# A change to a kernel

A Trainium2 kernel in raw Bass. Each change is traced through the code before it is run; then its result is given, and at the end why.

## The inputs

From the reference program:

~~~python
D_MODEL = 1024
BATCH = 1
SEQ = 256
DEPTH = 2
CHUNK = 64
Q_BLOCK = 128
HEAD_DIM = 64
MEM_LEN = 256
MEM_HEADS = 4
MEM_W = MEM_HEADS * HEAD_DIM
MIX_W = D_MODEL
BR_W = MIX_W - MEM_W
A_HEADS = BR_W // HEAD_DIM
B_HEADS = BR_W // (2 * HEAD_DIM)
LORA_W = 64
LORA_A = 64
N_A = DEPTH // 2
N_B = DEPTH - N_A
A_SHIFT = 3 * BR_W + LORA_W + LORA_A
A_IN = A_SHIFT + BR_W + 2 * MEM_W
B_IN = 2 * BR_W + 2 * MEM_W
NORM_EPS = 1e-6
LNX_EPS = 64e-5
DEPTH_2 = 1
N_META = 16
D_FF = 2816
RET_HEADS = 4
RET_DK = 256
RET_DV = 512
RET_CHUNK = 128
ATT_HEADS = 8
ATT_DH = 128
IDX_HEADS = 8
IDX_DH = 64
TOPK_MAX = 256
DSA_QBLOCK = 32
ROPE_THETA = 10000.0
EPS = 1e-6
RET_QK = RET_HEADS * RET_DK
RET_V = RET_HEADS * RET_DV
ATT_W = ATT_HEADS * ATT_DH
IDX_Q = IDX_HEADS * IDX_DH
IN_SPLITS = (RET_QK, RET_QK, RET_V, RET_V, ATT_W, ATT_W, ATT_W, IDX_Q, IDX_DH, IDX_HEADS, D_MODEL, D_MODEL)
D_IN = sum(IN_SPLITS)
_drawn_inputs = setup_inputs
def setup_inputs(seed=0):
    out = dict(first_inputs(seed))
    for name, value in second_inputs(seed + 1).items():
        if name != "x":
            out[name + "_2"] = value
    return out
def setup_inputs(seed=0):
    import zlib
    import numpy as np
    out = dict(_drawn_inputs(seed))
    spreads = {}
    factors = {'mem_norm': 7.294,
     'b_lam_q1': 2.758,
     'b_lam_k1': 4.443,
     'ffn1_norm_2': 8.0,
     'mix_norm_2': 5.692,
     'ffn2_norm_2': 21.468,
     'final_norm_2': 8.295}
    for name, (base, spread) in spreads.items():
        noise = np.random.default_rng([zlib.crc32(name.encode()), seed]).standard_normal(out[name].shape)
        drawn = base * np.exp(spread * noise) if base else spread * noise
        out[name] = __import__('jax').numpy.asarray(drawn.astype(out[name].dtype))
    for name, factor in factors.items():
        out[name] = (out[name] * factor).astype(out[name].dtype)
    return out
~~~

## The kernel

This version passes the check below. Parts that the changes do not touch are left out, as marked.

~~~python
import math
from contextlib import ExitStack
import numpy as np
import concourse.bass as bass
from concourse import mybir
P = 128
D = 1024
KT = D // P
S = 256
N_META = 16
T = S + N_META
MEM = 256
BR = 768
BT = BR // P
HD = 64
MW = 256
MT = MW // P
MEM_HEADS = 4
# ... lines 19 to 28 left out
CH = 128
DECAY_C = math.exp(-0.5)
MID = DECAY_C * CH / 2
# ... lines 32 to 50 left out
BLK = 32
# ... lines 52 to 55 left out
def weight_order():
# ... lines 57 to 61 left out
    ffn = lambda n: [(f"ffn{n}_{g}", p, KT) for p in range(FT) for g in ("gate", "up")] \
# ... lines 63 to 77 left out
COL, NCOL = {}, 0
for _name, _n in VECTORS:
    COL[_name] = NCOL
# ... lines 81 to 87 stand in the diff
    at, out = 0, {}
    for name, n in tables:
        out[name] = (at, n)
# ... lines 91 to 93 left out
OFF_R, W_R = offsets(TABLES_R)
OFF_B, W_B = offsets(TABLES_B)
def alibi_slopes(n):
    c = 2 ** int(math.floor(math.log2(n)))
# ... lines 98 to 106 left out
def const_tables():
    i = np.arange(P)
    r, c = i[:, None], i[None, :]
    a = {"ident": (r == c) * 1.0, "ones_d": np.full((P, P), 1.0 / D), "blk": (r // HD == c // HD) * 1.0,
         "blkm": (r // HD == c // HD) / HD, "ones": np.ones((P, P)), "ones128": np.full((P, P), 1.0 / P),
         "ones512": np.full((P, P), 1.0 / RET_DV), "mid": np.array([[MID, -MID]] * P)}
    t = np.concatenate([r, 128 + r, 128 + r], 1)
    key = np.arange(384)[None, :]
    key = np.where(key < 128, key, key - 128)
# ... lines 116 to 124 stand in the diff
    co, si = rope_tables(128)
    b["acos"], b["asin"] = np.concatenate([co, co]), np.concatenate([-si, si])
    co, si = rope_tables(64)
    b["icos"], b["isin"] = np.concatenate([co] * 4), np.concatenate([-si, -si, si, si])
    dec = np.zeros((P, RET_HEADS, KW))
    for h in range(RET_HEADS):
        g = np.log1p(-(2.0 ** (-5.0 - h)))
        for j, (q0, n) in enumerate(KQ):
            diff = (q0 + np.arange(n))[None, :] - (P * j + i)[:, None]
            dec[:, h, KO[j]:KO[j] + n] = np.where(diff >= 0, np.exp(g * np.maximum(diff, 0)), 0.0) / 16.0
# ... lines 135 to 140 left out
    pack = lambda tables, src: np.ascontiguousarray(
        np.concatenate([np.asarray(src[n], np.float32) for n, _ in tables], 1))
    return pack(TABLES_A, a), pack(TABLES_R, m), pack(TABLES_B, b)
# ... lines 144 to 146 left out
        self.sem, self.n, self.at = sem, 0, {}
    def up(self, key):
        self.n += 1
        self.at[key] = self.n
        return self.sem, 1
    def past(self, key):
        return self.sem, self.at.get(key, 0) if Signal.counting else self.at[key]
# ... lines 154 to 156 left out
    def up(self, key):
        return self.whole.up((self.name, key))
    def past(self, key):
        return self.whole.past((self.name, key))
class Lane:
    def __init__(self, engine):
        self.engine, self.met = engine, {}
    def wait_ge(self, sem, value):
        if self.met.get(sem, 0) < value:
            self.met[sem] = value
            self.engine.wait_ge(sem, value)
# ... lines 168 to 179 left out
def skewed(streams):
    live, streams = [], list(streams)
    while live or streams:
        if streams:
            live.append(streams.pop(0))
        for g in list(live):
            try:
                next(g)
            except StopIteration:
                live.remove(g)
# ... lines 190 to 196 left out
def build(nc, xT, memT, metaT, vecs, tab_a, tab_r, tab_b, lora, w, outT):
    with ExitStack() as ctx:
        signals = []
        def sem(name):
            return ctx.enter_context(nc.semaphore(name))
# ... lines 202 to 204 left out
        def steps_of(name, *names):
            whole = signal(name)
            return [Step(whole, n) for n in names]
        def sb(name, shape, scope=ctx, dt=F32):
            return scope.enter_context(nc.sbuf_tensor(name, shape, dt))
        banks = [ctx.enter_context(nc.psum_tensor(f"bank{i}", [P, 512], F32)) for i in range(8)]
# ... lines 211 to 226 left out
        ph = ExitStack()
        tr = sb("tr", [P, W_R], ph)
        zk = sb("zk", [P, BT, S], ph)
        zl = sb("zl", [P, S], ph)
# ... lines 231 to 233 left out
        zr, zv, gate0 = (sb(n, [P, BT, S], ph) for n in ("zr", "zv", "gate"))
        qm0 = sb("qm", [P, MT, MEM], ph)
        gm0 = sb("gm", [P, MT, MEM], ph)
        ed = sb("ed", [P, BT, 2, CH + 1], ph)
        inv = sb("inv", [P, BT, S], ph)
        av_ = sb("av_", [P, BT, S], ph)
        kk = sb("kkh", [P, BT, S], ph)
        lw = sb("lw", [P, BR], ph)
# ... lines 242 to 247 stand in the diff
        inner = ExitStack()
        vtok = sb("vtok", [P, 2, BR], inner)
# ... lines 250 to 254 left out
        ph.close()
        work_flat = work[:, :, :].rearrange("p a b -> p (a b)")
        xt_flat = xt_all[:, :, :].rearrange("p a b -> p (a b)")
        sqr_flat = sqr[:, :, :].rearrange("p a b -> p (a b)")
        tiles8 = lambda buf: buf.rearrange("p (k s) -> p k s", k=KT)
        mem_in, mem_sq = tiles8(work_flat[:, 0:KT * S]), tiles8(work_flat[:, KT * S:2 * KT * S])
        sq_x = tiles8(xt_flat[:, 0:KT * S])
# ... lines 262 to 269 stand in the diff
        kh, kl = sb("kh", [P, KT, S], ph, F32R), sb("kl", [P, KT, S], ph, F32R)
        ysq1 = sb("sq", [P, KT, S], ph)
        kT = sb("kT", [P, BT, S], ph)
        qT = sb("qT", [P, BT, S], ph)
        vt1 = sb("vt", [P, 2, BR], ph)
        rh1 = sb("rh", [P, BT, S], ph)
        gate1 = sb("gate1", [P, BT, S], ph)
        qm1 = sb("qm1", [P, MT, MEM], ph)
        gm1 = sb("gm1", [P, MT, MEM], ph)
        ybuf1 = sb("ybuf1", [P, KT, S], ph)
        mp1 = [sb(f"mp1{i}", [P, 2, MEM], ph) for i in range(3)]
        mpt1 = [sb(f"mpt1{i}", [P, 2, S], ph) for i in range(2)]
        mst1 = [sb(f"mst1{i}", [P, 8], ph) for i in range(4)]
        scb = [sb(f"scb{i}", [P, 2, 384], ph) for i in range(3)]
        ptb = [sb(f"ptb1{i}", [P, 384], ph) for i in range(2)]
        stb = [sb(f"stb{i}", [P, 16], ph) for i in range(4)]
        ph.close()
# ... lines 287 to 290 left out
        for n in (1, 2):
            ph = ExitStack()
# ... lines 293 to 319 left out
        def tabr(name):
            o, n = OFF_R[name]
            return tr[:, o:o + n]
# ... lines 323 to 331 left out
        b4 = lambda a: a.unsqueeze(1).broadcast_to([P, 4, P])
        v4 = lambda a: a.rearrange("p (g n) -> p g n", g=4)
# ... lines 334 to 336 left out
        gn_sq_ = work_flat[:, 0:BT * S].rearrange("p (j n) -> p j n", j=3)
        gn_rs = work_flat[:, BT * S:2 * BT * S].rearrange("p (j n) -> p j n", j=3)
# ... lines 339 to 341 left out
        lanes_flat, blocks_flat = sqr_flat[:, 0:BLK * BLK], sqr_flat[:, BLK * BLK:2 * BLK * BLK]
        lanes = lanes_flat.rearrange("p (r c) -> p r c", r=BLK)
# ... lines 344 to 349 stand in the diff
        def pieces(g):
            p, j = GROUPS[g]
            for q in range(4):
                yield q, 2 * j + q // 2, HD * p, (q % 2) * CH
        MAT = {(0, "ak"): sqr_flat[:, 0:1536], (1, "ak"): work_flat[:, 0:1536], (0, "rb"): work_flat[:, 1536:3072],
               (0, "rk"): work_flat[:, 3072:4608], (1, "rb"): work_flat[:, 4608:6144], (1, "rk"): sqr_flat[:, 0:1536]}
# ... lines 356 to 366 left out
        rs_sum, rs_max, rs_ln, rs = (signal(n) for n in ("rms_sum", "rms_max", "rms_ln", "rms_done"))
# ... lines 368 to 374 left out
        inv_e, ed_e = signal("decay_inv"), signal("decay_exp")
        k_sq = signal("key_sq")
        k_norm, bt, ah = steps_of("keys_by_vector", "norm", "b_tilde", "a_hat")
# ... lines 378 to 386 stand in the diff
        bon_mm, bon = signal("bonus_mm"), signal("bonus")
        mat_mm, mat_d, wmm, wd, umm, ud, ymm, yd, st_mm, st_d = (signal(n) for n in (
            "mat_mm", "mat", "w_mm", "w", "u_mm", "u", "y_mm", "y", "state_mm", "state"))
        ms, mtr, mo = steps_of("mem_att_by_tensor", "s", "turn", "o")
        mexp, mpt = steps_of("mem_att_by_scalar", "exp", "pt")
        mmax, mneg, mrec, mprob, ym = steps_of("mem_att_by_vector", "max", "neg", "rec", "prob", "y")
        qm_d, sg, gated = signal("q_mem"), signal("sigmoid"), signal("silu")
        gn_d, gn_sq = signal("gn_centred"), signal("gn_sq")
        gn_g, gn_w, gn = steps_of("gn_by_vector", "gain", "scaled", "y")
# ... lines 396 to 400 left out
        d_b, d_max, d_neg, d_rec, d_lam, d_mul, d_p, d_r = steps_of(
            "dif_by_vector", "bias", "max", "neg", "rec", "lam", "mul", "p", "r")
        d_s, d_tr, d_o = steps_of("dif_by_tensor", "s", "turn", "o")
        d_exp, d_pt, d_sq = steps_of("dif_by_scalar", "exp", "pt", "sq")
# ... lines 405 to 439 left out
        def schedule():
# ... lines 441 to 489 left out
            late, kept, between = [], [], []
# ... lines 491 to 513 left out
            def fill(n=1):
                for _ in range(n):
                    if between:
                        item = between.pop(0)
                        if callable(item):
                            item()
                            continue
                        name, panel = item
                        src, n_tok, evac = jobs[name](panel)
                        project(name, [panel], src, n_tok, evac, keep=True)
# ... lines 524 to 554 left out
            def memory_head(layer, h):
                ps, pts, sts_ = mem_rings[layer]
                p, f_p = ps.take()
                st, f_st = sts_.take()
                b, freed = bank.take()
                do("mem_a", layer, h, p, f_p, st, f_st, b, freed)
                bank.give(b, (mexp, (layer, h)))
                yield
                pt, f_pt = pts.take()
                b, freed = bank.take()
                do("mem_b", layer, h, p, pt, f_pt, b, freed)
                bank.give(b, (mpt, (layer, h)))
                ps.give(p, (mtr, (layer, h)))
                sts_.give(st, (mprob, (layer, h)))
                yield
                b, freed = bank.take()
                do("mem_c", layer, h, pt, b, freed)
                pts.give(pt, (mo, (layer, h)))
                bank.give(b, (ym, (layer, h)))
# ... lines 574 to 706 left out
            for p in LAYER0_LATE:
                between.append(("a_w_in", p))
                for _ in range(5 if p > 24 else 0):
                    if small_steps:
                        between.append(small_steps.pop(0))
# ... lines 712 to 721 stand in the diff
                        b, freed = bank.take()
                        do("mat", c, kind, p, half, b, freed)
# ... lines 724 to 739 left out
            def invert(g):
                do("tri_1", g)
                for level in (5, 6):
                    b, freed = bank.take()
                    do("tri_y", g, level, b, freed)
                    bank.give(b, (yy_d, (g, level)))
                    yield
                    if level < 6:
                        b, freed = bank.take()
                        do("tri_x", g, level, b, freed)
                        bank.give(b, (xx_d, (g, level)))
                    b, freed = bank.take()
# ... lines 752 to 762 stand in the diff
            fill()
            b, freed = bank.take()
# ... lines 765 to 774 left out
            fill(5)
            settle()
            step_y(1)
            def group_norm(j):
                da, f_a = bank.take()
                do("gn_a", j, da, f_a)
                yield
                b, freed = bank.take()
# ... lines 783 to 789 stand in the diff
            def scaled(which, first_panel):
                def evac(panel, b, n):
# ... lines 792 to 806 left out
            between.extend(LAYER1_BETWEEN)
# ... lines 808 to 1063 left out
        STAT = {
# ... lines 1065 to 1097 left out
        def sync_program(sp):
            on = Lane(sp)
            for kind, *a in steps:
# ... lines 1101 to 1111 left out
                elif kind == "load_rest":
                    sp.dma_start(lw[:, :], lora).then_inc(in_lw, 16)
# ... lines 1114 to 1120 left out
        def gpsimd_program(g):
            on = Lane(g)
            for kind, *a in steps:
                if kind == "mem_sq":
                    on.wait_ge(in_mem, 16)
                    for k in range(KT):
                        g.tensor_tensor(mem_sq[:, k, :], mem_in[:, k, :], mem_in[:, k, :], ALU.mult).then_inc(
                            *sq_p.up(("mem", k)))
                elif kind == "x_norm":
                    on.wait_ge(*rs.past("x0"))
                    for k in range(KT):
                        g.tensor_tensor(sq_x[:, k, :], x1(k), rstd[:, 0:S], ALU.mult).then_inc(*xr.up(k))
# ... lines 1133 to 1139 stand in the diff
                    on.wait_ge(*inv_e.past(i))
                    g.tensor_tensor(av_[:, i, :], av_[:, i, :], inv[:, i, :], ALU.mult).then_inc(*k_ai.up(i))
                    on.wait_ge(*k_norm.past(i))
# ... lines 1143 to 1146 left out
                elif kind == "bonus_a":
# ... lines 1148 to 1155 left out
                    on.wait_ge(*ed_e.past(i))
                    g.tensor_tensor(by_chunk(zr, i), by_chunk(zr, i), ed[:, i, :, 1:CH + 1], ALU.mult).then_inc(
                        *rhat.up(i))
                elif kind == "silu" and a[0] == "gate":
# ... lines 1160 to 1162 left out
                    g.tensor_scalar(zk[:, i, :], zk[:, i, :], col("lnb", i), None, ALU.add).then_inc(*bon_l.up(i))
# ... lines 1164 to 1180 left out
                elif kind == "rope":
                    fam, panel, b, m, t, f_t, s, f_s_, _ = a
                    n_tok = ROPE[fam][3](panel)
                    on.wait_ge(*rp_b.past((fam, panel)))
                    g.tensor_tensor(ROPE[fam][2](panel), tmp2[t][:, 0:n_tok], tmp2[s][:, 0:n_tok], ALU.add).then_inc(
                        *rp.up((fam, panel)))
                elif kind == "ret_rope":
# ... lines 1188 to 1193 left out
                    g.tensor_tensor(dst[:, 2 * h + 1, :], part[2], part[3], ALU.add).then_inc(
                        *rr.up((which, h)))
        def scalar_program(s):
# ... lines 1197 to 1202 left out
            def rsqrt(tag, out, x, add=eps):
                tables(ACT.Ln)
                on.wait_ge(*const_d.past(0))
                on.wait_ge(*rs_sum.past(tag))
                s.activation(out, x, ACT.Ln, bias=add).then_inc(*rs_ln.up(tag))
# ... lines 1208 to 1214 left out
            for kind, *a in steps:
                if kind == "w_hi":
# ... lines 1217 to 1220 left out
                    s.activation(splits[buf][0][:, 0:nk * P], raws[n % N_RAW][:, 0:nk * P], ACT.Copy).then_inc(
                        *w_hi.up(n))
                elif kind == "mem_split":
# ... lines 1224 to 1226 left out
                    for k in range(KT):
                        s.activation((mh1 if layer else mh)[:, k, :], mem_in[:, k, :], ACT.Copy,
                                     scale=col(f"memn{layer}", k)).then_inc(*in_hi.up((f"mem{layer}", k)))
# ... lines 1230 to 1236 left out
                elif kind == "x_split":
                    for k in range(KT):
                        on.wait_ge(*xr.past(k))
                        s.activation(xh[:, k, 0:S], sq_x[:, k, :], ACT.Copy, scale=col("pre0", k)).then_inc(
# ... lines 1241 to 1252 left out
                elif kind == "shift":
# ... lines 1254 to 1256 left out
                    s.activation(zdst(panel), banks[b][:, 0:S], ACT.Copy, scale=keep_mu[:, panel:panel + 1]).then_inc(
# ... lines 1258 to 1274 left out
                elif kind == "decay":
# ... lines 1276 to 1282 left out
                    s.activation(ed[:, i, :, :], ed[:, i, :, :], ACT.Exp, bias=mid[:, 0:1],
                                 scale=-DECAY_C).then_inc(*ed_e.up(i))
# ... lines 1285 to 1306 left out
                elif kind == "qm":
                    j, b, n = a
                    on.wait_ge(*used.past(n))
                    s.activation(qm0[:, j, :], banks[b][:, 0:S], ACT.Copy).then_inc(*qm_d.up(j))
                elif kind == "tri_0":
                    g = a[0]
                    on.wait_ge(*nlt_d.past(g))
                    for r in range(P // BLK):
                        o = slice(r * BLK, (r + 1) * BLK)
                        last = s.activation(blocks[o, 4 * g:4 * g + 4, :], v4(slot(g)[0])[o, :, o], ACT.Copy)
                    last.then_inc(*blk_d.up(g))
# ... lines 1318 to 1327 stand in the diff
                    on.wait_ge(*used.past(STREAM.index(("w_mem1", 3, 0, KT))))
                    s.activation(vtok[:, c, part * 384:(part + 1) * 384], banks[b][:, 0:384], ACT.Copy).then_inc(
                        *vt_d.up((c, part)))
                elif kind == "bk_tok":
                    which, part, b, freed = a
                    on.wait_ge(*bk_mm.past((which, part)))
                    s.activation((btok, ktok)[which][:, part * 384:(part + 1) * 384], banks[b][:, 0:384],
                                 ACT.Copy).then_inc(*bk_d.up((which, part)))
                elif kind == "w":
                    c, p, b, freed = a
                    on.wait_ge(*wmm.past((c, p)))
                    s.activation(wu_w[:, p, :], banks[b][:, 0:BT * HD], ACT.Copy).then_inc(*wd.up((c, p)))
                elif kind == "u":
                    c, p, b, freed = a
                    on.wait_ge(*umm.past((c, p)))
                    s.activation(wu_u[:, p, :], banks[b][:, 0:BT * HD], ACT.Copy, scale=-1.0).then_inc(
                        *ud.up((c, p)))
                elif kind == "y":
                    c, i, b, freed = a
                    on.wait_ge(*ymm.past((c, i)))
                    s.activation(ysb[:, i, c * CH:(c + 1) * CH], banks[b][:, 0:CH], ACT.Copy).then_inc(
                        *yd.up((c, i)))
                elif kind == "mem_a":
                    layer, h, p, f_p, st, f_st, b, freed = a
                    pb, sc = MEMQ[layer][2][p], banks[b][:, :].rearrange("p (t m) -> p t m", t=2)
# ... lines 1353 to 1359 stand in the diff
                                            scale=HD ** -0.5, accum_out=st[:, 4 + t:5 + t])
                    last.then_inc(*mexp.up((layer, h)))
                elif kind == "mem_b":
# ... lines 1363 to 1365 left out
                    s.activation(MEMQ[layer][3][pt][:, :, :], banks[b][:, :].rearrange("p (k q) -> p k q", k=2),
                                 ACT.Copy).then_inc(*mpt.up((layer, h)))
                elif kind == "gn_a":
                    j, b, freed = a
                    on.wait_ge(*gn_d.past(j))
                    on.wait_ge(*ymm.past((1, BT - 1)))
# ... lines 1372 to 1375 left out
                elif kind == "branch0":
                    for j in range(3):
                        on.wait_ge(*gn.past(j))
                        s.activation(xh[:, 2 * j:2 * j + 2, 0:S], pair(ysb, j), ACT.Copy, scale=1.0).then_inc(
                            *in_hi.up(("y0", j)))
                    on.wait_ge(*ym.past((0, MEM_HEADS - 1)))
                    s.activation(xh[:, BT:KT, 0:S], qm0[:, :, :], ACT.Copy, scale=1.0).then_inc(*in_hi.up(("y0", 3)))
                elif kind == "branch":
                    for i in range(BT):
                        on.wait_ge(*branch.past(i))
                        s.activation(xh[:, i, 0:S], rh1[:, i, :], ACT.Copy, scale=1.0).then_inc(*in_hi.up(("y1", i)))
                    for j in range(MT):
                        on.wait_ge(*ym.past((1, 2 * j + 1)))
                        s.activation(xh[:, BT + j, 0:S], qm1[:, j, :], ACT.Copy, scale=1.0).then_inc(
                            *in_hi.up(("y1", BT + j)))
                elif kind == "mo_evac":
                    layer, panel, b, n = a
                    on.wait_ge(*used.past(n))
                    if layer == 0:
                        on.wait_ge(*ymm.past((1, BT - 1)))
# ... lines 1396 to 1400 left out
                elif kind == "mo_split":
# ... lines 1402 to 1405 left out
                    on.wait_ge(*rs_sum.past(f"mo{layer}"))
                    for i in (k, k + 1):
                        s.activation(xh[:, i, 0:T - lo], res[:, i, lo:T], ACT.Copy, scale=col(tag, i)).then_inc(
# ... lines 1409 to 1420 left out
                elif kind == "kv_split":
                    for k in range(KT):
                        on.wait_ge(*in_lo.past(("pre1", k)))
                        s.activation(kh[:, k, :], x1(k), ACT.Copy, scale=col("kvn", k)).then_inc(
# ... lines 1425 to 1440 left out
                elif kind == "dif_t":
# ... lines 1442 to 1444 left out
                    s.activation(ptb[pt][:, :], banks[b][:, 0:384], ACT.Copy).then_inc(*d_pt.up(h))
# ... lines 1446 to 1467 left out
                elif kind == "ffn_up":
                    n, panel, b, m, t, g, u, f_u_ = a
                    on.wait_ge(*f_x.past((n, panel)))
                    s.activation(hid[n][0][:, panel, :], tmp2[t][:, 0:FFN_TOK[n]], ACT.Copy).then_inc(
# ... lines 1472 to 1498 left out
                elif kind == "rg":
# ... lines 1500 to 1505 left out
                    s.activation(yh[:, panel, :], tmp2[t][:, 0:S], ACT.Copy, scale=1.0).then_inc(
# ... lines 1507 to 1522 left out
                elif kind == "att_t":
# ... lines 1524 to 1527 left out
                    s.activation(pr[pt][0:16, 384:PW], banks[bb][0:16, 0:S], ACT.Copy).then_inc(*at_pt.up(h))
                elif kind == "att_o":
# ... lines 1530 to 1532 left out
                    s.activation(xh[:, h, 0:S], banks[b][:, 0:S], ACT.Copy, scale=1.0).then_inc(*in_hi.up(("ya", h)))
                elif kind == "att_out":
# ... lines 1535 to 1537 left out
                    s.activation(yh[:, panel, :], merged[:, panel, :], ACT.Copy, scale=1.0).then_inc(
                        *in_hi.up(("mg", panel)))
        def vector_program(v):
# ... lines 1541 to 1547 left out
            for kind, *a in steps:
# ... lines 1549 to 1555 left out
                elif kind == "constants":
                    v.memset(eps, EPS)
                    v.memset(lnx_eps, LNX_EPS).then_inc(*const_d.up(0))
                    v.memset(ed[:, :, :, 0:1], 0.0).then_inc(*zeroed.up(0))
                    on.wait_ge(in_cols, 16)
                    v.tensor_scalar(keep_mu, cols[:, COL["mu"]:COL["mu"] + Z_TILES], -1.0, 1.0, ALU.mult, ALU.add)
                    v.tensor_scalar(keep_ka, cols[:, COL["ka"]:COL["ka"] + BT], -1.0, 1.0, ALU.mult, ALU.add).then_inc(
                        *kept_d.up(0))
                elif kind == "mem_split":
                    layer, = a
                    hi, lo = (mh1, ml1) if layer else (mh, ml)
                    for k in range(KT):
                        on.wait_ge(*in_hi.past((f"mem{layer}", k)))
# ... lines 1569 to 1571 left out
                elif kind == "km":
                    layer, panel, b, n = a
                    on.wait_ge(*used.past(n))
                    on.wait_ge(*rs.past("mem"))
# ... lines 1576 to 1595 left out
                elif kind == "shift":
# ... lines 1597 to 1599 left out
                    v.scalar_tensor_tensor(dst[:, 1:S], banks[b][:, 0:S - 1], col("mu", panel), dst[:, 1:S], ALU.mult,
                                           ALU.add).then_inc(*z.up(panel))
# ... lines 1602 to 1616 left out
                elif kind == "key_b":
                    i, t, t2, b, freed = a
                    ka = tmp1[t][:, :]
                    on.wait_ge(*rs_sum.past(f"key{i}"))
# ... lines 1621 to 1628 left out
                    on.wait_ge(*ed_e.past(i))
                    v.tensor_tensor(by_chunk(kk, i), by_chunk(kk, i), ed[:, i, :, 0:CH], ALU.mult).then_inc(*ah.up(i))
                elif kind == "tri_0":
                    g, b, freed = a
                    on.wait_ge(*in_hi.past(("mem1", KT - 1)))
                    on.wait_ge(*rs_sum.past("mem"))
                    on.wait_ge(in_tr, 16)
                    on.wait_ge(*nl_mm.past(g))
                    v.tensor_tensor(v4(slot(g)[0]), v4(banks[b][:, :]), b4(tabr("neg_up")), ALU.mult).then_inc(
                        *nlt_d.up(g))
                elif kind == "lane":
                    s, = a
                    n = BLK - 1 - s
                    on.wait_ge(*(ln.past(s - 1) if s > 1 else ln_in.past(0)))
                    prod = lanes_tmp[:, 0:s * n].rearrange("p (r c) -> p r c", r=s)
                    v.tensor_tensor(prod, lanes[:, 0:s, s:s + 1].broadcast_to([P, s, n]),
                                    lanes[:, s:s + 1, s + 1:BLK].broadcast_to([P, s, n]), ALU.mult).then_inc(
                        *ln_m.up(s))
                    on.wait_ge(*ln_m.past(s))
                    v.tensor_tensor(lanes[:, 0:s, s + 1:BLK], lanes[:, 0:s, s + 1:BLK], prod, ALU.add).then_inc(
                        *ln.up(s))
                elif kind == "lanes_in":
                    on.wait_ge(*blk_zero.past(0))
                    for g in range(6):
                        on.wait_ge(*blk_d.past(g))
                    v.transpose(col_first(lanes), col_first(blocks)).then_inc(*ln_in.up(1))
                    on.wait_ge(*ln_in.past(1))
                    on.wait_ge(*agate.past(BT - 1))
                    on.wait_ge(*lr_sig.past(BT - 1))
                    v.memset(lanes_diag, 1.0).then_inc(*ln_in.up(0))
# ... lines 1659 to 1683 stand in the diff
                    on.wait_ge(*z.past(12 + i))
                    on.wait_ge(*bon_t.past(i))
                    v.tensor_tensor(zk[:, i, :], banks[b][:, 0:S], zv[:, i, :], ALU.mult).then_inc(*bon.up(i))
                elif kind == "mat":
                    c, which, p, half, b, freed = a
# ... lines 1689 to 1695 stand in the diff
                        for g in range(6):
                            on.wait_ge(*t_mm.past((g, 6)))
                    v.tensor_tensor(mats(c, which, p, half).rearrange("p (g n) -> p g n", g=3),
                                    banks[b][:, 0:384].rearrange("p (g n) -> p g n", g=3),
                                    mask_.unsqueeze(1).broadcast_to([P, 3, P]), ALU.mult).then_inc(
                        *mat_d.up((c, which, p, half)))
# ... lines 1702 to 1713 stand in the diff
                    y2, rs2 = flat2(pair(ysb, j)), gn_rs[:, j, :]
                    on.wait_ge(*rs.past(f"gn{j}"))
# ... lines 1716 to 1720 left out
                    v.tensor_tensor(y2, y2, flat2(pair(zk, j)), ALU.add).then_inc(*gn.up(j))
# ... lines 1722 to 1767 left out
                elif kind == "mo_add":
# ... lines 1769 to 1775 left out
                    v.tensor_tensor(r2, r2, y2, ALU.add).then_inc(*mo_x.up((layer, k)))
# ... lines 1777 to 1784 left out
                elif kind == "phase" and a[0] in (0, 1):
                    on.wait_ge(*sq_a.past((MO[a[0]][3], KT - 1)))
                    on.wait_ge(*rs_sum.past(f"mo{a[0]}"))
# ... lines 1788 to 1812 left out
                elif kind == "dif_s":
# ... lines 1814 to 1818 left out
                    v.scalar_tensor_tensor(pb[:, c, :], tab("dist"), -slopes[h], banks[b][:, 0:384], ALU.mult,
                                           ALU.add).then_inc(*d_b.up((h, c)))
# ... lines 1821 to 1860 left out
                elif kind in ("ffn_down", "mix_out"):
# ... lines 1862 to 1866 left out
                    if kind == "mix_out":
                        v.tensor_tensor(x, x, banks[b][:, 0:n_tok], ALU.add).then_inc(*f_res.up((tag, panel)))
                    else:
                        v.scalar_tensor_tensor(x, banks[b][:, 0:n_tok], 0.5, x, ALU.mult, ALU.add).then_inc(
# ... lines 1871 to 1881 left out
                elif kind == "rope":
                    fam, panel, b, m, t, f_t, s_, f_s_, _ = a
# ... lines 1884 to 1928 left out
                elif kind == "choose":
# ... lines 1930 to 1941 left out
                    else:
                        v.tensor_scalar(mask[0:n, c], s, 0.7 * TAKEN, -BIG, ALU.is_gt, ALU.mult).then_inc(*mk_a.up(j))
                        on.wait_ge(*mk_a.past(j))
                        v.tensor_tensor(mask[0:n, c], mask[0:n, c], tabb("adm")[0:n, c], ALU.add).then_inc(*mk_b.up(j))
# ... lines 1946 to 2005 left out
                elif kind == "att_s":
# ... lines 2007 to 2013 left out
                    v.scalar_tensor_tensor(pb[:, :], banks[b][:, 0:QW], 128 ** -0.5, mask[:, :], ALU.mult,
                                           ALU.add).then_inc(*at_m.up(h))
# ... lines 2016 to 2034 left out
                elif kind == "att_out":
# ... lines 2036 to 2042 left out
                    v.tensor_tensor(merged[:, panel, :], merged[:, panel, :], gatt[:, panel, :], ALU.add).then_inc(
# ... lines 2044 to 2053 left out
        def tensor_program(pe):
            on = Lane(pe)
            def norm_sum(tag, table, b, n_tok, tiles):
                for k, x in enumerate(tiles):
                    last = pe.matmul(banks[b][:, 0:n_tok], tab(table), x, start=(k == 0), stop=(k == len(tiles) - 1))
                last.then_inc(*rs_sum.up(tag))
            for kind, *a in steps:
# ... lines 2061 to 2076 left out
                elif kind == "stat":
                    tag, b, freed = a
                    sq_tile, n_tok, _ = STAT[tag]
# ... lines 2080 to 2085 left out
                    last.then_inc(*rs_sum.up(tag))
# ... lines 2087 to 2112 left out
                elif kind == "tri_0":
                    g, b, freed = a
                    after(on, freed)
                    for q, i, o, t0 in pieces(g):
                        on.wait_ge(*bt.past(i))
                        on.wait_ge(*ah.past(i))
                        last = pe.matmul(banks[b][:, q * P:(q + 1) * P], av_[o:o + HD, i, t0:t0 + CH],
                                         kk[o:o + HD, i, t0:t0 + CH], start=True, stop=True)
                    last.then_inc(*nl_mm.up(g))
                elif kind == "tri_y":
                    g, level, b, freed = a
                    nlt, xx, yy = slot(g)
                    on.wait_ge(*xx_d.past((g, level - 1)))
                    on.wait_ge(*nlt_d.past(g))
                    after(on, freed)
                    for q in range(4):
                        c = slice(q * P, (q + 1) * P)
                        last = pe.matmul(banks[b][:, c], nlt[:, c], xx[:, c], start=True, stop=True)
                    last.then_inc(*y_mm.up((g, level)))
                elif kind in ("tri_x", "tri_t"):
                    g, level, b, freed = a
# ... lines 2134 to 2140 stand in the diff
                        c = slice(q * P, (q + 1) * P)
                        last = pe.matmul(banks[b][:, c], left[:, c], right[:, c], start=True, stop=True)
                    last.then_inc(*done.up((g, level)))
                elif kind == "v_tok":
                    c, part, b, freed = a
                    after(on, freed)
                    for n in range(3):
                        i = 3 * part + n
                        on.wait_ge(*z.past(12 + i))
                        last = pe.transpose(banks[b][:, n * P:(n + 1) * P], zv[:, i, c * CH:(c + 1) * CH], ident)
                    last.then_inc(*vt_mm.up((c, part)))
                elif kind == "bk_tok":
                    which, part, b, freed = a
                    after(on, freed)
                    for n in range(3):
                        i = 3 * part + n
                        on.wait_ge(*ktil.past(i))
                        last = pe.transpose(banks[b][:, n * P:(n + 1) * P], (av_, inv)[which][:, i, 0:CH], ident)
# ... lines 2159 to 2165 left out
                elif kind == "mat":
# ... lines 2167 to 2169 left out
                    for n in range(3):
                        i, o = 3 * half + n, HD * p
                        on.wait_ge(*ktil.past(i))
                        on.wait_ge(*(ah if which == "ak" else rhat).past(i))
# ... lines 2174 to 2191 left out
                elif kind == "u":
# ... lines 2193 to 2195 left out
                    for i in range(BT):
                        g, q = 3 * p + i // 2, 2 * (i % 2) + c
                        on.wait_ge(*xt_d.past((g, 6)))
# ... lines 2199 to 2202 left out
                elif kind == "y":
# ... lines 2204 to 2217 left out
                    last.then_inc(*ymm.up((c, i)))
# ... lines 2219 to 2230 left out
                elif kind == "gn_a":
# ... lines 2232 to 2236 left out
                    pe.matmul(banks[b][:, :], tabr("cen"), flat2(pair(ysb, j)), start=True, stop=True).then_inc(
# ... lines 2238 to 2274 left out
                elif kind == "mo_stat":
# ... lines 2276 to 2280 left out
                    if k == KT - 1:
                        last.then_inc(*rs_sum.up(f"mo{layer}"))
# ... lines 2283 to 2400 left out
        block = ctx.enter_context(nc.Block())
        @block.sync
        def _(e):
            sync_program(nc.sync)
        @block.gpsimd
        def _(e):
            gpsimd_program(nc.gpsimd)
        @block.scalar
        def _(e):
            scalar_program(nc.scalar)
        @block.vector
        def _(e):
            vector_program(nc.vector)
        @block.tensor
        def _(e):
# ... lines 2416 to 2420 left out
    I = {k: np.asarray(v) for k, v in inputs.items()}
# ... lines 2422 to 2426 left out
        return nc.dram_tensor(name, a.shape, _mybir.dt.from_np(a.dtype), kind="ExternalInput").ap()
# ... lines 2428 to 2479 left out
~~~

## The check

Each version is built for the chip and then run in the instruction-level simulator with its race detector on. The run must end, and the outputs must be finite and agree with the reference within bounds. A version can fail by a data race, a semaphore race, a deadlock, NaN or inf, wrong values, a read of memory that it has not written, or a refusal by the build. The simulator fills memory that was never written with NaN and refuses most reads of bytes that still belong to an earlier tile.

## Change 1, to the kernel above

~~~diff
--- before.py
+++ after.py
@@ -81,7 +81,7 @@
     NCOL += _n
 TABLES_A = [("ident", P), ("ones_d", P), ("blk", P), ("blkm", P), ("ones", P), ("ones128", P), ("ones512", P),
             ("dist", 384), ("mid", 2)]
-TABLES_R = [(n, P) for n in ("neg_up", "m5", "m6", "up", "upinc", "cen")]
+TABLES_R = [(n, P) for n in ("neg_up", "up", "upinc", "cen")]
 TABLES_B = [("rcos", T), ("rsin", T), ("acos", T), ("asin", T), ("icos", T), ("isin", T), ("decay", RET_HEADS * KW),
             ("adm", QW)]
 def offsets(tables):
@@ -116,9 +116,6 @@
     tok = np.where(np.arange(384)[None, :] < 128, t[:, :1], t[:, 1:2])
     a["dist"] = np.where(key // 64 <= tok // 64, np.abs(tok - key), BIG)
     m = {"neg_up": (c > r) * -1.0, "up": (c > r) * 1.0, "upinc": (c >= r) * 1.0}
-    for j in (5, 6):
-        n = 1 << j
-        m[f"m{j}"] = ((r // (2 * n) == c // (2 * n)) & (r // n > c // n)) * 1.0
     m["cen"] = a["ident"] - a["blkm"]
     b = {}
     b["rcos"], b["rsin"] = rope_tables(256)
@@ -242,6 +239,7 @@
         work = sb("work", [P, 6, 1024], ph)
         xt_all = sb("xt_all", [P, 6, 512], ph)
         mrs = sb("mrs", [P, MEM], ph)
+        ed_end = sb("ed_end", [P, BT], ph)
         inner = ExitStack()
         mh, ml = sb("mh", [P, KT, S], inner, F32R), sb("ml", [P, KT, S], inner, F32R)
         inner.close()
@@ -262,8 +260,10 @@
         ysb = zv
         st1 = sqr_flat[:, 2 * BR:2 * BR + BT * HD].rearrange("p (i n) -> p i n", i=BT)
         st1_flat = sqr_flat[:, 2 * BR:2 * BR + BT * HD]
-        quarter = [xt_flat[:, i * 512:(i + 1) * 512].rearrange("p (a b) -> p a b", a=2) for i in range(4)]
-        mp0, mpt0 = quarter[0:2], quarter[2:4]
+        ed_flat = ed[:, :, :, :].rearrange("p i c t -> p (i c t)")
+        half0 = [a.rearrange("p (a b) -> p a b", a=2) for a in (
+            ed_flat[:, 0:512], ed_flat[:, 512:1024], ed_flat[:, 1024:1536], lw[:, 0:512])]
+        mp0, mpt0 = half0[0:2], half0[2:4]
         ybuf0 = tiles8(work_flat[:, 0:2048])
         ysq0 = tiles8(work_flat[:, 2048:4096])
         ph = ExitStack()
@@ -344,6 +344,9 @@
         blocks = blocks_flat.rearrange("p (m c) -> p m c", m=BLK)
         lanes_tmp, lanes_diag = zl[:, :], lanes_flat[:, 0:BLK * BLK:BLK + 1]
         col_first = lambda a: a.rearrange("p a c -> p c a")
+        BELOW = {5: [(slice(32, 64), slice(0, 32)), (slice(96, 128), slice(64, 96))],
+                 6: [(slice(64, 128), slice(0, 64))]}
+        by_block = xt_flat.rearrange("p (m c) -> p m c", m=24)
         def slot(g):
             o = 3072 + (g % 3) * 1024
             return work_flat[:, g * 512:(g + 1) * 512], work_flat[:, o:o + 512], work_flat[:, o + 512:o + 1024]
@@ -378,9 +381,9 @@
         k_f = signal("key_factor")
         k_ai, k_mod, ktil, bon_r, bon_t, bon_l, rhat, bg, gl = steps_of(
             "keys_by_pool", "a_inv", "mod", "k_tilde", "bonus_r", "bonus_in", "bonus_lnb", "r_hat", "bonus_gated", "gate_scaled")
-        nlt_d, ln_in, ln_m, ln, ln_out, xx_d, yy_d, xt_d = steps_of(
-            "inverse_by_vector", "nlt", "lanes_in", "lane_product", "lane", "lanes_out", "x", "y", "t")
-        blk_d, xts = steps_of("inverse_by_scalar", "block", "scattered")
+        nlt_d, ln_in, ln_m, ln, ln_out, xts_v, xx_d, yy_d = steps_of(
+            "inverse_by_vector", "nlt", "lanes_in", "lane_product", "lane", "lanes_out", "scattered", "x", "y")
+        blk_d, xts, xt_d, ed_kept = steps_of("inverse_by_scalar", "block", "scattered", "t", "decay_end")
         nl_mm, y_mm, x_mm, t_mm = steps_of("inverse_by_tensor", "l", "y", "x", "t")
         xt_zero, blk_zero = steps_of("inverse_zeroed", "t", "blocks")
         vt_mm, vt_d, bk_mm, bk_d = (signal(n) for n in ("v_turn", "v_tok", "bk_turn", "bk_tok"))
@@ -712,10 +715,11 @@
             do("lanes_in")
             for s in range(1, BLK - 1):
                 do("lane", s)
-                if s % 5 < 4 and len(between) > 3:
+                if len(between) > 4:
                     fill()
             do("lanes_out")
-            fill()
+            do("ed_end")
+            fill(2)
             def masked(c, kind):
                 for p in range(2):
                     for half in range(2):
@@ -752,11 +756,20 @@
                     do("tri_t", g, level, b, freed)
                     bank.give(b, (xt_d, (g, level)))
                     yield
+            def head(h):
+                g = memory_head(0, h)
+                next(g)
+                yield
+                yield
+                next(g)
+                yield
+                yield
+                for _ in g:
+                    pass
+            skewed([invert(0), invert(1), invert(2), head(0), head(1)])
             masked(0, "ak")
-            skewed(invert(g) for g in range(3))
             step_w(0)
-            fill()
-            skewed(invert(g) for g in range(3, 6))
+            skewed([invert(3), invert(4), invert(5), head(2), head(3)])
             masked(1, "ak")
             step_u(0)
             masked(0, "rb")
@@ -783,7 +796,7 @@
                 do("gn_b", j, da, b, freed)
                 bank.give(b, (rs_ln, f"gn{j}"))
                 bank.give(da, (gn_w, j))
-            skewed([group_norm(j) for j in range(3)] + [memory_head(0, h) for h in range(MEM_HEADS)])
+            skewed(group_norm(j) for j in range(3))
             do("branch0")
             mix_out(0)
             do("phase", 0)
@@ -1133,7 +1146,9 @@
                 elif kind == "zero":
                     on.wait_ge(*in_lo.past(("h0", KT - 1)))
                     g.memset(blocks[:, 24:BLK, :], 0.0).then_inc(*blk_zero.up(0))
-                    g.memset(xt_flat, 0.0).then_inc(*xt_zero.up(0))
+                    g.memset(xt_flat, 0.0)
+                    on.wait_ge(*rs_sum.past("mem"))
+                    g.memset(work_flat[:, 3072:6144], 0.0).then_inc(*xt_zero.up(0))
                 elif kind == "key_b":
                     i, t, t2, b, freed = a
                     on.wait_ge(*k_f.past(i))
@@ -1318,10 +1333,20 @@
                 elif kind == "lanes_out":
                     on.wait_ge(*ln_out.past(0))
                     on.wait_ge(*xt_zero.past(0))
-                    for r in range(P // BLK):
+                    for r in (0, 1):
                         o = slice(r * BLK, (r + 1) * BLK)
-                        s.activation(xt_flat.rearrange("p (m c) -> p m c", m=24)[o, :, o], blocks[o, 0:24, :],
-                                     ACT.Copy).then_inc(*xts.up(r))
+                        s.activation(by_block[o, :, o], blocks[o, 0:24, :], ACT.Copy).then_inc(*xts.up(r))
+                elif kind == "ed_end":
+                    for i in range(BT):
+                        on.wait_ge(*ed_e.past(i))
+                    s.activation(ed_end[:, :], ed[:, :, 0, CH:CH + 1], ACT.Copy).then_inc(*ed_kept.up(0))
+                elif kind == "tri_t":
+                    g, level, b, freed = a
+                    xt = v4(xt_all[:, g, :])
+                    on.wait_ge(*t_mm.past((g, level)))
+                    for rows, cols_ in BELOW[level]:
+                        last = s.activation(xt[cols_, :, rows], v4(banks[b][:, :])[cols_, :, rows], ACT.Copy)
+                    last.then_inc(*xt_d.up((g, level)))
                 elif kind == "v_tok":
                     c, part, b, freed = a
                     on.wait_ge(*vt_mm.past((c, part)))
@@ -1353,7 +1378,11 @@
                     st = MEMQ[layer][4][st]
                     tables(ACT.Exp)
                     on.wait_ge(*mneg.past((layer, h)))
-                    on.wait_ge(*ymm.past((1, BT - 1)))
+                    if layer == 0:
+                        on.wait_ge(*ed_kept.past(0))
+                        for i in range(BT):
+                            on.wait_ge(*rhat.past(i))
+                            on.wait_ge(*ah.past(i))
                     after(on, f_p)
                     for t in range(2):
                         last = s.activation(pb[:, t, :], sc[:, t, :], ACT.Exp, bias=st[:, 2 + t:3 + t],
@@ -1659,25 +1688,28 @@
                 elif kind == "lanes_out":
                     on.wait_ge(*ln.past(BLK - 2))
                     v.transpose(col_first(blocks), col_first(lanes)).then_inc(*ln_out.up(0))
+                    on.wait_ge(*ln_out.past(0))
+                    on.wait_ge(*xt_zero.past(0))
+                    for r in (2, 3):
+                        o = slice(r * BLK, (r + 1) * BLK)
+                        v.tensor_copy(by_block[o, :, o], blocks[o, 0:24, :]).then_inc(*xts_v.up(r))
                 elif kind == "tri_1":
                     g, = a
-                    on.wait_ge(*xts.past(P // BLK - 1))
+                    on.wait_ge(*xts.past(1))
+                    on.wait_ge(*xts_v.past(3))
                     v.transpose(slot(g)[1], xt_all[:, g, :]).then_inc(*xx_d.up((g, 4)))
                 elif kind == "tri_y":
                     g, level, b, freed = a
                     on.wait_ge(*y_mm.past((g, level)))
-                    v.tensor_tensor(v4(slot(g)[2]), v4(banks[b][:, :]), b4(tabr(f"m{level}")), ALU.mult).then_inc(
-                        *yy_d.up((g, level)))
+                    for rows, cols_ in BELOW[level]:
+                        last = v.tensor_copy(v4(slot(g)[2])[rows, :, cols_], v4(banks[b][:, :])[rows, :, cols_])
+                    last.then_inc(*yy_d.up((g, level)))
                 elif kind == "tri_x":
                     g, level, b, freed = a
-                    xx = slot(g)[1]
                     on.wait_ge(*x_mm.past((g, level)))
-                    v.tensor_tensor(xx, xx, banks[b][:, :], ALU.add).then_inc(*xx_d.up((g, level)))
-                elif kind == "tri_t":
-                    g, level, b, freed = a
-                    xt = xt_all[:, g, :]
-                    on.wait_ge(*t_mm.past((g, level)))
-                    v.tensor_tensor(xt, xt, banks[b][:, :], ALU.add).then_inc(*xt_d.up((g, level)))
+                    for rows, cols_ in BELOW[level]:
+                        last = v.tensor_copy(v4(slot(g)[1])[rows, :, cols_], v4(banks[b][:, :])[rows, :, cols_])
+                    last.then_inc(*xx_d.up((g, level)))
                 elif kind == "bonus_b":
                     i, t, b, freed = a
                     on.wait_ge(*bon_mm.past(i))
@@ -1689,7 +1721,8 @@
                     mask_ = tabr("up" if which == "ak" else "upinc")
                     on.wait_ge(*mat_mm.past((c, which, p, half)))
                     if (c, which) == (0, "ak"):
-                        on.wait_ge(*xts.past(P // BLK - 1))
+                        on.wait_ge(*xts.past(1))
+                        on.wait_ge(*xts_v.past(3))
                     elif (c, which) == (1, "rk"):
                         on.wait_ge(*wmm.past((0, 1)))
                     else:
@@ -1702,12 +1735,12 @@
                 elif kind == "state":
                     ba, f_a, bb, f_b = a
                     on.wait_ge(*st_mm.past(0))
+                    on.wait_ge(*ed_kept.past(0))
                     for i in range(BT):
-                        on.wait_ge(*ed_e.past(i))
                         for p in range(2):
                             o, at = HD * p, (i % 3) * P + HD * p
                             last = v.tensor_scalar(st1[o:o + HD, i, :], banks[bb if i > 2 else ba][o:o + HD, at:at + HD],
-                                                   ed[o:o + HD, i, 0, CH:CH + 1], math.exp(-MID), ALU.mult, ALU.mult)
+                                                   ed_end[o:o + HD, i:i + 1], math.exp(-MID), ALU.mult, ALU.mult)
                         last.then_inc(*st_d.up(i))
                 elif kind == "gn_b":
                     j, da, b, freed = a
@@ -2134,7 +2167,8 @@
                     nlt, xx, yy = slot(g)
                     xt = xt_all[:, g, :]
                     on.wait_ge(*yy_d.past((g, level)))
-                    on.wait_ge(*(xt_d.past((g, level - 1)) if level > 5 else xts.past(P // BLK - 1)))
+                    on.wait_ge(*(xt_d.past((g, 5)) if level > 5 else xts.past(1)))
+                    on.wait_ge(*xts_v.past(3))
                     after(on, freed)
                     left, right, done = (xt, yy, x_mm) if kind == "tri_x" else (yy, xt, t_mm)
                     for q in range(4):
~~~

### Trace

1. The hunks in order.
 - `TABLES_R` and `const_tables` drop `m5` and `m6`.
 - `ed_end` `[P, BT]` is added in SBUF.
 - `mp0` and `mpt0` move from `xt_flat` to `ed_flat[:, 0:1536]` and `lw[:, 0:512]`.
 - `BELOW` and `by_block` are added.
 - `xt_d` and the new `ed_kept` belong to the scalar semaphore, and `xts_v` to the vector one.
 - `fill` counts change, and the `ed_end` step is issued.
 - `head` streams join the two `skewed` inversions; `masked(0, "ak")` moves after the first one, and the group norm loses the memory heads.
 - `zero` also clears `work_flat[:, 3072:6144]`.
 - Scalar gets `lanes_out` rows 0 and 1, `ed_end`, `tri_t`, and new waits in `mem_a`.
 - Vector gets `lanes_out` rows 2 and 3, and block copies in `tri_y` and `tri_x`.
 - `mat` waits change, `state` reads `ed_end`, and the tensor waits for `tri_x`/`tri_t` change.

2. Tables and space. `tabr("m5")` and `tabr("m6")` are used nowhere in the new printed code. `W_R` falls from 768 to 512 columns, 1024 bytes less, while `ed_end` adds 24. `pack` and `offsets` use the same list, so later offsets agree. Space closes.

3. View sizes. `ed` has 6 * 2 * 129 = 1548 elements per partition, and 1536 are taken. `lw` has 768 and 512 are taken. Each view is `[P, 2, 256]`, as before.

4. Algebra of level 5. `tri_y` forms L X and keeps rows 32:64 by cols 0:32 and rows 96:128 by cols 64:96. The old mask `r // n > c // n` inside one 64-block names exactly these for n = 32. X is block diagonal, so X Y has nonzeros only in those blocks, where `xx` held zero from the transpose of a block-diagonal `xt`. A copy therefore equals the old add. `tri_t` gives Y^T X^T, whose blocks are partitions 0:32 by cols 32:64 and 64:96 by 96:128, which is `xt[cols_, :, rows]`.

5. Does `yy` keep old blocks that the mask used to clear? Yes: at level 6 the level-5 blocks remain, since only rows 64:128 by cols 0:64 are written. The kept output is X[64:128, :] Y[:, 0:64]. X[64:128, 0:64] is zero at that point, so only Y[64:128, 0:64] enters, and all of it is new. Group 3 in slot 0 starts with group 0's level-6 block. Its level-5 outputs use Y[32:64, 0:32] and Y[96:128, 64:96], both new. The other products land outside the copied regions. Values close.

6. Is unwritten `yy` multiplied? A matmul's read of `yy` where it was never written would fail the check, whatever zeros it is multiplied by. `g.memset(work_flat[:, 3072:6144], 0.0).then_inc(*xt_zero.up(0))` covers all three slots' `xx` and `yy` (3072 + 3 * 1024 = 6144). Vector waits `xt_zero.past(0)` in `lanes_out`, before its first `yy` write, and tensor waits `yy_d`.

7. Does that memset cross `mem_sq` (2048:4096)? Its reader is the `mem` statistic, and `on.wait_ge(*rs_sum.past("mem"))` precedes the memset. `mem_in` ends at 2048. The earlier `xt_flat` memset lost its increment and now rests on the later one. The Trainium skill's TensorE page gives GPSIMD as strict FIFO per Q7, and its GPSIMD page says completion needs all eight cores. So the later increment covers every core's earlier memset. Where the `zero` step stands relative to the `mem` stat is left out.

8. `xt` ordering. `tri_1` transposes `xt_all[:, g, :]` after `xts.past(1)` and `xts_v.past(3)`, all four row groups. At level 5 tensor waits both. At level 6 `xt_d.past((g, 5))` is a later count of the same scalar semaphore as `xts`, so it covers it. Scalar writes `xt` after `t_mm((g, 5))`. The `tri_x` matmul that also reads `xt` precedes `tri_t` on TensorE, whose matmuls complete in program order. The vector transpose precedes `yy_d`, which gated that matmul. No open pair remains.

9. `xx` and `yy` reuse. Vector's level-6 `yy` write waits `y_mm((g, 6))`, issued after `t_mm((g, 5))` on tensor. Group 3's transpose into slot 0 follows vector's wait on `y_mm((0, 6))`, the last reader of that `xx`. Group 3's `yy` write waits `y_mm((3, 5))`, after `t_mm((0, 6))`. These close.

10. `MAT` aliases. `(0, "ak")` writes `sqr_flat[:, 0:1536]`, over lanes and part of blocks. It waits scalar's and vector's scatters. `(1, "ak")` lies on `nlt` of groups 0 to 2, and its wait loop over `t_mm.past((g, 6))` covers six groups. Moving `masked(0, "ak")` later still leaves it before `step_w(0)`.

11. Reuse of `ed`. Printed readers after the decay step's own Exp are vector `ah`, gpsimd `rhat`, scalar `ed_end` and formerly `state`. The first `mp0` write is the Exp in `mem_a`, after `ed_kept.past(0)` and all six `rhat` and `ah`. `state` now reads `ed_end` after `ed_kept`. The `mpt0` copies come later on scalar, and `ed_flat[:, 1024:1536]` is covered by the same waits. For `lw`, decay products precede `ed_e`; the other lora product precedes `agate.past(BT - 1)`, which vector meets before `ln_out`, and scalar meets `ln_out` before the heads. Other aliases of `lw` are in left-out lines.

12. Is `ed_end`'s copy legal? The output is `[P, 6]` and the input `ed[:, :, 0, CH:CH + 1]` is `[P, 6, 1]`. Element counts agree at 6 per partition; ranks differ. The printed copies otherwise give both sides equal ranks. Whether the builder compares shapes or counts is not shown, and the Trainium skill does not say. This stays a risk.

13. Engine rules for the block copies. Partition starts are 0, 32, 64 and 96 with sizes 32 or 64, equal on both sides. PSUM is read by ScalarE and VectorE only, each bank after its tensor increment. `bank.give(b, (xt_d, (g, level)))` now resolves to the scalar increment, which is the real last reader.

14. Deadlock through order. Trips s = 1 to 30 drain `between` to 4 if it starts with at most 34, then `fill(2)` leaves 2. The heads come before those 2. A head needs `qm0` and its gate, panels 25 to 28 by size (19 + 6 tiles before). Up to five small steps follow each panel above 24, so with natural order and enough small steps the last two items are small steps. The list and order are left out. If `bonus_a(5)` were last, `rhat` would follow on gpsimd's own queue, and no printed line makes that depend on a head. No printed cycle.

15. Head rings. Each `skewed` call has two heads, and `mp0` and `mpt0` have two entries each. `ps.give` happens at `mem_b`, `pts.give` at `mem_c`, so heads 2 and 3 wait on earlier uses. In `head`, `mem_a`, `mem_b` and `mem_c` are each two yields apart, and banks are given in the same step as taken. `mem_c` writes `qm0`, which `branch0` reads after `ym`.

16. Weighing. No fault is certain. The riskiest new access is the Exp into `ed`'s bytes, closed by `on.wait_ge(*rhat.past(i))`, `ah` and `ed_kept`. The riskiest arithmetic is the unmasked `yy`, closed by step 5. Remaining doubts are the rank difference (build) and the left-out order of the last two `between` items (deadlock). The forecast is a pass.

Verdict before the run: it passes the check (chance of passing: 77 in 100).

### Result

The version passed the check. It also gave the right result on a Trainium2 chip.

## Why change 1 passed

A near version failed with a data race:

~~~text
RaceCondition: Serialization hazard (Pool instruction with Q7 core 4 reading SBUF partitions 64-79 then Pool instruction with Q7 core 0 reading SBUF partitions 64-79): the earlier instruction is Pool instruction #63 and engine Pool is only synchronized with Pool instructions through #62 when the current instruction issues; two Q7 cores both reading, or both writing, the same 16 SBUF partitions at the same time can corrupt data and hang the Pool engine (seen on trn2 hardware). Make the Pool engine wait for the earlier instruction's completion before it issues the current one.
Earlier instruction:
[cut]
~~~

From that version to this one (the hunks that bear on the fault; 2 others are left out):

~~~diff
--- before.py
+++ after.py
@@ -382,9 +382,9 @@
         k_ai, k_mod, ktil, bon_r, bon_t, bon_l, rhat, bg, gl = steps_of(
             "keys_by_pool", "a_inv", "mod", "k_tilde", "bonus_r", "bonus_in", "bonus_lnb", "r_hat", "bonus_gated", "gate_scaled")
-        nlt_d, ln_in, ln_m, ln, ln_out, xx_d, yy_d = steps_of(
-            "inverse_by_vector", "nlt", "lanes_in", "lane_product", "lane", "lanes_out", "x", "y")
+        nlt_d, ln_in, ln_m, ln, ln_out, xts_v, xx_d, yy_d = steps_of(
+            "inverse_by_vector", "nlt", "lanes_in", "lane_product", "lane", "lanes_out", "scattered", "x", "y")
         blk_d, xts, xt_d, ed_kept = steps_of("inverse_by_scalar", "block", "scattered", "t", "decay_end")
         nl_mm, y_mm, x_mm, t_mm = steps_of("inverse_by_tensor", "l", "y", "x", "t")
-        xt_zero, blk_zero, xts_p = steps_of("inverse_by_pool", "t_zeroed", "blocks_zeroed", "scattered")
+        xt_zero, blk_zero = steps_of("inverse_zeroed", "t", "blocks")
         vt_mm, vt_d, bk_mm, bk_d = (signal(n) for n in ("v_turn", "v_tok", "bk_turn", "bk_tok"))
         bon_mm, bon = signal("bonus_mm"), signal("bonus")
@@ -1150,9 +1150,4 @@
                     on.wait_ge(*rs_sum.past("mem"))
                     g.memset(work_flat[:, 3072:6144], 0.0).then_inc(*xt_zero.up(0))
-                elif kind == "lanes_out":
-                    on.wait_ge(*ln_out.past(0))
-                    for r in (2, 3):
-                        o = slice(r * BLK, (r + 1) * BLK)
-                        g.tensor_copy(by_block[o, :, o], blocks[o, 0:24, :]).then_inc(*xts_p.up(r))
                 elif kind == "key_b":
                     i, t, t2, b, freed = a
@@ -1694,8 +1689,13 @@
                     on.wait_ge(*ln.past(BLK - 2))
                     v.transpose(col_first(blocks), col_first(lanes)).then_inc(*ln_out.up(0))
+                    on.wait_ge(*ln_out.past(0))
+                    on.wait_ge(*xt_zero.past(0))
+                    for r in (2, 3):
+                        o = slice(r * BLK, (r + 1) * BLK)
+                        v.tensor_copy(by_block[o, :, o], blocks[o, 0:24, :]).then_inc(*xts_v.up(r))
                 elif kind == "tri_1":
                     g, = a
                     on.wait_ge(*xts.past(1))
-                    on.wait_ge(*xts_p.past(3))
+                    on.wait_ge(*xts_v.past(3))
                     v.transpose(slot(g)[1], xt_all[:, g, :]).then_inc(*xx_d.up((g, 4)))
                 elif kind == "tri_y":
~~~

The easiest place to break is the scatter of rows 64 to 127 into `by_block`. The line that keeps it right is `v.tensor_copy(by_block[o, :, o], blocks[o, 0:24, :])` for `r in (2, 3)`, issued on Vector after `ln_out.past(0)` and `xt_zero.past(0)`.

The near version ran the same copy as `g.tensor_copy`. Its operands start at partition 64 for `r` = 2. By the settled rule, Pool cores are counted from the operand's start, so core 0 reads partitions 64-79. An earlier Pool instruction over all 128 partitions has core 4 there. The message names exactly these two reads and says Pool was synchronized only through #62, not #63. Of the two copies only the one for `r` = 2 reads partitions 64-79 with core 0; #63 is not named. Its only wait, `ln_out.past(0)`, is a Vector count, and by the message it did not cover Pool instruction #63.

Vector has no Q7 cores, so the move removes the hazard. The printed Pool instructions that remain here start at partition 0. The consumers follow the move: `tri_1`, `mat` and the tensor step wait `xts_v.past(3)`. The rule comes from the message and the settled core map.

The other new risks hold as well: `yy` is cleared before use, and `ed` is overwritten only after `ed_kept`, `rhat` and `ah`.

The trace in hindsight. The forecast was right. Steps 5, 6, 8 and 11 carried it: the unmasked `yy`, its clearing, the scatter waits and the reuse of `ed`.



No step asked why rows 2 and 3 scatter on Vector, or what partition start a Pool operand may have; step 13 covered only Scalar and Vector starts. Step 11 did not mention that layer 1's `mem_a` loses its `ymm` wait.

The result settles step 12 (`[P, 6]` against `[P, 6, 1]` builds) and step 14 (no deadlock from the last two `between` items). Steps 7, 11 and 14 rested partly on left-out lines: the place of `zero`, other aliases of `lw`, and the `between` list. The trace named no second fault.

To carry over. When a block copy over partitions 64 or 96 is given to an engine, check whether that engine is Pool: its cores are counted from the operand's start, so it then needs a wait or an explicit drain that covers Pool's own earlier instructions in which a different Q7 core reads, or writes, the same 16 partitions as it does, not only a wait on the producer.
